# A change to a kernel

A Trainium2 kernel in Tile for eight cores. Each change is traced through the code before it is run; then its result is given, and at the end why.

## The inputs

From the reference program:

~~~python
D_MODEL = 1024
BATCH = 1
SEQ = 2048
DEPTH = 1
CHUNK = 64
GM_BLOCK = 128
GM_HEADS = 4
GM_HEAD_DIM = 128
GM_DIM = GM_HEADS * GM_HEAD_DIM
HG_HEADS = 4
HG_DK = 128
HG_DV = 128
HG_FDIM = HG_HEADS * HG_DK
HG_IDIM = HG_HEADS * HG_DV
N_BRANCH = 2
D_FF = 2816
CONV_W = 3
EPS = 1e-6
TINY = 1e-30
LB_MAX = 0.999
IN_SIZES = (GM_DIM, GM_DIM, HG_FDIM, HG_FDIM, HG_IDIM, HG_IDIM, N_BRANCH * D_MODEL)
IN_COLS = 2 * GM_DIM + 2 * HG_FDIM + 2 * HG_IDIM + N_BRANCH * D_MODEL
kernel_name = "hybrid_gmlp_hgrn2_convffn_trunk"
_drawn_inputs = setup_float32
def setup_float32(seed: int = 0) -> dict:
    key = jax.random.key(0)
    ks = jax.random.split(key, 20)
    f32 = jnp.float32
    def nrm(k, shape, scale):
        return jax.random.normal(k, shape, f32) * scale
    return {
        "x": nrm(ks[0], (BATCH, SEQ, D_MODEL), 1.0),
        "mix_norm": 1.0 + nrm(ks[1], (DEPTH, D_MODEL), 0.05),
        "w_in": nrm(ks[2], (DEPTH, D_MODEL, IN_COLS), D_MODEL ** -0.5),
        "gm_ln_g": 1.0 + nrm(ks[3], (DEPTH, GM_DIM), 0.05),
        "gm_ln_b": nrm(ks[4], (DEPTH, GM_DIM), 0.02),
        "gm_ws": nrm(ks[5], (DEPTH, GM_HEADS, GM_BLOCK, GM_BLOCK), GM_BLOCK ** -0.5),
        "gm_bs": 1.0 + nrm(ks[6], (DEPTH, GM_HEADS, GM_BLOCK), 0.1),
        "hg_lb_logits": nrm(ks[7], (DEPTH, HG_FDIM), 0.5),
        "hg_norm_g": 1.0 + nrm(ks[8], (DEPTH, HG_DV), 0.05),
        "w_br_gm": nrm(ks[9], (DEPTH, GM_DIM, D_MODEL), GM_DIM ** -0.5),
        "w_br_hg": nrm(ks[10], (DEPTH, HG_IDIM, D_MODEL), HG_IDIM ** -0.5),
        "w_out": nrm(ks[11], (DEPTH, D_MODEL, D_MODEL), D_MODEL ** -0.5),
        "ffn_norm": 1.0 + nrm(ks[12], (DEPTH, D_MODEL), 0.05),
        "w_up": nrm(ks[13], (DEPTH, D_MODEL, 2 * D_FF), D_MODEL ** -0.5),
        "conv_w": nrm(ks[14], (DEPTH, CONV_W, 2 * D_FF), CONV_W ** -0.5),
        "conv_b": nrm(ks[15], (DEPTH, 2 * D_FF), 0.02),
        "w_down": nrm(ks[16], (DEPTH, D_FF, D_MODEL), D_FF ** -0.5),
        "final_norm": 1.0 + nrm(ks[17], (D_MODEL,), 0.05),
    }
def setup_float32(seed=0):
    import zlib
    import numpy as np
    out = dict(_drawn_inputs(seed))
    spreads = {}
    factors = {'gm_ln_g': 4.112,
     'gm_ln_b': 8.0,
     'hg_norm_g': 3.474,
     'conv_b': 4.232,
     'gm_bs': 2.955,
     'ffn_norm': 2.711}
    for name, (base, spread) in spreads.items():
        noise = np.random.default_rng([zlib.crc32(name.encode()), seed]).standard_normal(out[name].shape)
        drawn = base * np.exp(spread * noise) if base else spread * noise
        out[name] = __import__('jax').numpy.asarray(drawn.astype(out[name].dtype))
    for name, factor in factors.items():
        out[name] = (out[name] * factor).astype(out[name].dtype)
    return out
def setup_inputs():
    return {k: jnp.asarray(v).astype(jnp.bfloat16) for k, v in setup_float32(0).items()}
~~~

## The kernel

This version passes the check below. Lines that stand in the diff are not repeated here, as marked.

~~~python
import numpy as np
from concourse import mybir, bass
from concourse.masks import make_identity
from concourse.libnrt import PhysicalAddress, get_dma_mask_from_physical, logical_to_physical_core_id
from concourse.kernels.custom_comms.operand import DstId, remote_transfer
AF = mybir.ActivationFunctionType
OP = mybir.AluOpType
F32 = mybir.dt.float32
BF = mybir.dt.bfloat16
D = 1024
TOK = 256
NH = 4
DFF = 2816
EPS = 1e-6
TINY = 1e-30
ALL = [list(range(8))]
def input_shard_spec():
    return {"x": (None, ("core_a", "core_b", "hbm"), None)}
def _rank_table():
    t = np.zeros((8, 128, 24), np.float32)
    for p in range(8):
        for r in range(8):
            t[p, :, r] = 1.0 if r < p else 0.0
            t[p, :, 8 + r] = 0.0 if r < p else 1.0
            t[p, :, 16 + r] = 1.0 if r == p - 1 else 0.0
    return t.reshape(8, 128 * 24)
def _level_masks():
    m = np.zeros((128, 6, 32), np.int32)
    for p in range(128):
        j = p % 32
        for i in range(32):
            m[p, 0, i] = 1 if i == j else 0
            for li, h in enumerate((1, 2, 4, 8, 16)):
                ok = (j // (2 * h) == i // (2 * h)) and (j // h) % 2 == 0 and (i // h) % 2 == 1
                m[p, 1 + li, i] = 1 if ok else 0
    return m
def kernel(tc, ins, outs):
    nc = tc.nc
    PE, V, S, G = nc.tensor, nc.vector, nc.scalar, nc.gpsimd
    out = outs[0]
    x_d = ins["x"]
    w_in = ins["w_in"][0].rearrange("(k p) c -> p k c", p=128)
    w_up = ins["w_up"][0].rearrange("(k p) c -> p k c", p=128)
    w_down = ins["w_down"][0].rearrange("(k p) c -> p k c", p=128)
    w_gm = ins["w_br_gm"][0].rearrange("(k p) c -> p k c", p=128)
# ... lines 46 to 60 stand in the diff
            return t
        def wgrp(w, c0, n=512):
            return wtile(w[:, :, c0:c0 + n])
        xs = sp.tile([128, 2, D], BF, name="xs")
        nc.sync.dma_start(out=xs[:, 0, :], in_=x_d[0, 0:128, :])
# ... lines 66 to 78 stand in the diff
        pid = nc.sync.partition_id()
# ... lines 80 to 85 stand in the diff
        nc.sync.dma_start(out=bs[:], in_=ins["gm_bs"][0].rearrange("(o h) i -> o (h i)", o=1))
        warm = cp.tile([128, 512], BF, name="warm")
        V.memset(warm[:], 0.0)
        ident = cp.tile([128, 128], BF, name="ident")
        make_identity(nc, ident[:])
        ones_r = cp.tile([1, 128], BF, name="ones_r")
        V.memset(ones_r[:], 1.0)
        mhalf = cp.tile([128, 8], F32, name="mhalf")
# ... lines 94 to 161 stand in the diff
            V.tensor_scalar(fg[:, hp, :], fg[:, hp, :], TINY, None, OP.max)
            for h in (2 * pr, 2 * pr + 1):
# ... lines 164 to 234 stand in the diff
                            t0 = b * 128 + s * 32
                            PE.matmul(p[s * 32:(s + 1) * 32, h * 2 + b, :], lhsT=M[:, h, t0:t0 + 32], rhs=M[:, h, t0 + 32:t0 + 64],
# ... lines 237 to 261 stand in the diff
        PE.transpose(pc[:, 184:185], stg[0:1, 6, :], ident[0:1, 0:1])
        V.tensor_copy(cst[:], pc[:, 0:185])
        g2f = cst[:, 176:184]
        gnf = cst[:, 184:185]
# ... lines 266 to 388 stand in the diff
        V.tensor_reduce(hred[:], hsel[:].rearrange("p r c -> p c r"), mybir.AxisListType.X, OP.add)
        V.tensor_copy(h2T[:, :, 0:2], hred[:].rearrange("p (k t) -> p k t", t=2))
        ccx.close()
        es1.close()
        p2 = es.enter_context(tc.tile_pool(name="ffn", bufs=1, reuse_waits="tile"))
        t2p = es.enter_context(tc.tile_pool(name="ffntmp", bufs=4, reuse_waits="tile"))
        actT = p2.tile([128, 22, TOK], BF, name="actT")
        wdt = [p2.tile([128, 4 if i < 5 else 2, D], BF, name=f"wd{i}") for i in range(6)]
# ... lines 397 to 460 stand in the diff
                root = PhysicalAddress.from_phys(logical_to_physical_core_id(base, arm.node_id_4, trn_type="TRN2"))
                def mask_from(r):
                    return get_dma_mask_from_physical(
                        logical_to_physical_core_id(base + r, arm.node_id_4, trn_type="TRN2"), root.phys)
                total = sum(bin(mask_from(r)).count("1") for r in range(8))
                for i, (b, hf) in enumerate(pieces):
                    sl = slice(hf * 512, (hf + 1) * 512)
                    c2.remote_dma_fused([remote_transfer(
                        dst_ids=[DstId(rid=root.rid, pnc=root.pnc)], dma_engine_mask=mask_from(rank),
# ... lines 470 to 477 stand in the diff
~~~

## The check

Each version is built for the chip and then run in the instruction-level simulator with its race detector on. The run must end, and the outputs must be finite and agree with the reference within bounds. A version can fail by a data race, a semaphore race, a deadlock, NaN or inf, wrong values, a read of memory that it has not written, or a refusal by the build. The simulator fills memory that was never written with NaN and refuses most reads of bytes that still belong to an earlier tile. Tile gives a tile its slot at its first write; tiles of one tag take their slots in the order in which the code first writes them, while other ready work may be reordered; a deadlock over slots is found when the kernel is built. The race detector takes semaphore waits and drains, with what follows from them, as order. Queue order serves between TensorE's matmuls and transposes, except in the row-tile case below; on another engine it does not order a compute instruction's write after an earlier compute instruction's read, whatever the distance. It also counts as data races, when nothing orders them, two engines on one PSUM bank and 32-partition quadrant, reads included; two matmuls from different row tiles of one tiling mode into one bank and quadrant; and two Pool instructions in which different Q7 cores both read or both write the same 16 partitions, the cores being counted from each operand's start partition. A wait on an engine's compute instruction covers its earlier compute instructions. Most reads of SBUF or PSUM bytes last written under another tensor's name are refused, padding included.

## Change 1, to the kernel above

~~~diff
--- before.py
+++ after.py
@@ -46,15 +46,24 @@
     w_hg = ins["w_br_hg"][0].rearrange("(k p) c -> p k c", p=128)
     w_o = ins["w_out"][0].rearrange("(k p) c -> p k c", p=128)
     from contextlib import ExitStack
+    ET = mybir.EngineType
     with ExitStack() as es:
         cp = es.enter_context(tc.tile_pool(name="const", bufs=1))
         pp = es.enter_context(tc.tile_pool(name="persist", bufs=1))
         sm_ = es.enter_context(tc.tile_pool(name="small", bufs=8))
         wp = es.enter_context(tc.tile_pool(name="wts", bufs=8))
-        ps = es.enter_context(tc.tile_pool(name="psum", bufs=4, space=bass.MemoryType.PSUM))
+        ps = es.enter_context(tc.tile_pool(name="psum", bufs=2, space=bass.MemoryType.PSUM))
         es1 = ExitStack()
         sp = es1.enter_context(tc.tile_pool(name="act", bufs=1))
         tp = es1.enter_context(tc.tile_pool(name="tmp", bufs=2))
+        ms = ExitStack()
+        ms.enter_context(tc.manual_schedule(engines={ET.PE, ET.Activation, ET.DVE, ET.Pool, ET.SP}))
+        side = [0]
+        def pa4(shape, dt, name):
+            return ps.tile(shape, dt, name=name, tag="a", bufs=4)
+        def pbc(shape, dt, name):
+            side[0] ^= 1
+            return ps.tile(shape, dt, name=name, tag="bc"[side[0]])
         def wtile(src):
             t = wp.tile([128, src.shape[1], src.shape[2]], BF, name="w", tag="w")
             nc.sync.dma_start(out=t[:], in_=src)
@@ -66,13 +75,18 @@
         stg = cp.tile([44, 7, 128], BF, name="stg")
         S.dma_start(out=stg[0:8, 4, :], in_=ins["mix_norm"][0].rearrange("(k p) -> k p", p=128))
         nc.sync.dma_start(out=xs[:, 1, :], in_=x_d[0, 128:256, :])
-        wf = wgrp(w_in, 1536)
+        wfh = []
+        for i in range(2):
+            t = sp.tile([128, 8, 256], BF, name=f"wf{i}")
+            nc.sync.dma_start(out=t[:], in_=w_in[:, :, 1536 + 256 * i:1792 + 256 * i])
+            wfh.append(t)
         nc.sync.dma_start(out=stg[:, 0:3, :], in_=ins["conv_w"][0].rearrange("t (c p) -> c t p", p=128))
         nc.sync.dma_start(out=stg[:, 3, :], in_=ins["conv_b"][0].rearrange("(c p) -> c p", p=128))
         nc.sync.dma_start(out=stg[0:8, 5, :], in_=ins["ffn_norm"][0].rearrange("(k p) -> k p", p=128))
         nc.sync.dma_start(out=stg[0:1, 6, :], in_=ins["hg_norm_g"][:, :])
+        wq = wgrp(w_in, 1024)
         wi = wgrp(w_in, 2048)
-        wq = wgrp(w_in, 1024)
+        wgt = [wgrp(w_in, 3072)]
         mk = cp.tile([128, 6, 32], mybir.dt.int32, name="mk")
         mtab = nc.inline_tensor(_level_masks(), name="level_masks")
         nc.sync.dma_start(out=mk[:], in_=mtab[:, :, :])
@@ -80,6 +94,7 @@
         rt = cp.tile([128, 24], F32, name="rt")
         rtab = nc.inline_tensor(_rank_table(), name="rank_table")
         nc.sync.dma_start(out=rt[:], in_=rtab[bass.ds(pid, 1), :].rearrange("o (p c) -> (o p) c", p=128))
+        wgt.append(wgrp(w_in, 3584))
         wsn = cp.tile([128, 4, 128], BF, name="wsn")
         nc.sync.dma_start(out=wsn[:], in_=ins["gm_ws"][0].rearrange("h i j -> i h j"))
         bs = cp.tile([1, 512], BF, name="bs")
@@ -94,68 +109,85 @@
         V.memset(mhalf[:], -0.5)
         zer = cp.tile([128, TOK], F32, name="zer")
         V.memset(zer[:], 0.0)
-        pwm = ps.tile([128, 512], F32, name="pwm", tag="b")
-        for i in range(10):
+        bs256 = sp.tile([128, NH, TOK], F32, name="bs256", tag="C4")
+        V.memset(bs256[:, :, TOK - 1:TOK], 1.0)
+        AS = sp.tile([128, 8, 32], BF, name="AS")
+        V.memset(AS[:], 0.0)
+        pwm = pa4([128, 512], F32, "pwm")
+        for i in range(9):
             PE.matmul(pwm[:], lhsT=warm[:, 0:128], rhs=warm[:], start=True, stop=True)
         g1f = cp.tile([128, 8], F32, name="g1f")
-        pg = ps.tile([128, 8], BF, name="pg", tag="b")
+        pg = pa4([128, 8], BF, "pg")
         PE.transpose(pg[:], stg[0:8, 4, :], ident[0:8, 0:8])
-        V.tensor_copy(g1f[:], pg[:])
         st_all = sp.tile([128, 8, 520], BF, name="st_all", tag="big1")
         hal_all = sp.tile([128, 8, 16], BF, name="hal_all")
         ccx = ExitStack()
         cc = ccx.enter_context(tc.collective(replica_groups=ALL, shared_outs=[st_all[:], hal_all[:]], sems=2))
-        def rstd(ss, n, scale):
-            V.tensor_scalar(ss, ss, scale, EPS, OP.mult, OP.add)
+        def rpow(ss, n):
             rr = sm_.tile([128, n], F32, name="rr", tag="rr", bufs=8)
             G.tensor_tensor(rr[:], ss, mhalf[:, 0:n], OP.pow)
             return rr
-        def to_T(src, dst, b, g, eng):
+        def stat(name):
+            return sm_.tile([128, 1], F32, name=name, tag="ss", bufs=16)
+        def transp(src, pts):
             for half in range(2):
-                pt = ps.tile([128, 4, 128], BF, name="pt", tag="b")
                 for kk in range(4):
                     kt = half * 4 + kk
-                    PE.transpose(pt[:, kk, :], src[:, kt * 128:(kt + 1) * 128], ident[:])
-                if eng[half] is V:
-                    V.tensor_tensor(dst[:, half * 4:half * 4 + 4, :], pt[:],
-                                    g[:, half * 4:half * 4 + 4].unsqueeze(2).broadcast_to([128, 4, 128]), OP.mult)
-                else:
-                    for kk in range(4):
-                        kt = half * 4 + kk
-                        S.activation(dst[:, kt, :], pt[:, kk, :], AF.Copy, scale=g[:, kt:kt + 1])
+                    PE.transpose(pts[half][:, kk, :], src[:, kt * 128:(kt + 1) * 128], ident[:])
+        def evac_T(pts, dst, g):
+            V.tensor_tensor(dst[:, 0:4, :], pts[0][:], g[:, 0:4].unsqueeze(2).broadcast_to([128, 4, 128]), OP.mult)
+            for kk in range(4):
+                S.activation(dst[:, 4 + kk, :], pts[1][:, kk, :], AF.Copy, scale=g[:, 4 + kk:5 + kk])
         hT = sp.tile([128, 8, TOK], BF, name="hT", tag="B4")
         xn = sp.tile([128, 2, D], BF, name="xn", tag="A4")
+        sts = []
         for b in range(2):
-            junk = tp.tile([128, D], BF, name="junk", tag="junk", bufs=2)
-            ss = sm_.tile([128, 1], F32, name="ss", tag="ss", bufs=8)
+            sA, sB, t = stat("sA"), stat("sB"), stat("t")
+            junk = tp.tile([128, 512], BF, name="junk", tag="junk", bufs=4)
+            S.activation(junk[:], xs[:, b, 0:512], AF.Square, accum_out=sA[:])
+            junk = tp.tile([128, 512], BF, name="junk", tag="junk", bufs=4)
+            V.scalar_tensor_tensor(junk[:], xs[:, b, 512:D], 1.0, xs[:, b, 512:D], OP.mult, OP.mult, accum_out=sB[:])
+            V.tensor_scalar(sB[:], sB[:], 1.0 / D, EPS, OP.mult, OP.add)
+            V.tensor_scalar(t[:], sA[:], 1.0 / D, sB[:], OP.mult, OP.add)
+            sts.append(rpow(t[:], 1))
             if b == 0:
-                S.activation(junk[:], xs[:, b, :], AF.Square, accum_out=ss[:])
-            else:
-                V.scalar_tensor_tensor(junk[:], xs[:, b, :], 1.0, xs[:, b, :], OP.mult, OP.mult, accum_out=ss[:])
-            rr = rstd(ss[:], 1, 1.0 / D)
-            V.tensor_scalar(xn[:, b, :], xs[:, b, :], rr[:], None, OP.mult)
-            to_T(xn[:, b, :], hT[:, :, b * 128:(b + 1) * 128], b, g1f, (V, S))
-        def mmT(dst, w, c, rhs, nk=8, k0=0):
+                V.tensor_copy(g1f[:], pg[:])
+        Bp = sp.tile([128, NH, TOK], F32, name="Bp")
+        G.memset(Bp[:], 1.0)
+        AT = sp.tile([128, NH, 2, 128], BF, name="AT")
+        G.memset(AT[:], 0.0)
+        for b in range(2):
+            for hf in range(2):
+                V.tensor_scalar(xn[:, b, hf * 512:(hf + 1) * 512], xs[:, b, hf * 512:(hf + 1) * 512], sts[b][:], None, OP.mult)
+            pts = [pbc([128, 4, 128], BF, "pt") for _ in range(2)]
+            transp(xn[:, b, :], pts)
+            evac_T(pts, hT[:, :, b * 128:(b + 1) * 128], g1f)
+        def mmT(dst, w, c, rhs, nk=8):
             for kt in range(nk):
                 PE.matmul(dst, lhsT=w[:, kt, c * 128:(c + 1) * 128], rhs=rhs(kt), start=kt == 0, stop=kt == nk - 1)
-        def pair_T(w, rhs=lambda kt: hT[:, kt, :]):
-            for pr in range(2):
-                p = ps.tile([128, 2, TOK], F32, name="pp", tag="a")
-                for c in range(2):
-                    mmT(p[:, c, :], w, pr * 2 + c, rhs)
-                yield pr, p
-        def nat(w):
-            for b in range(2):
-                p = ps.tile([128, 512], F32, name="pn", tag="a")
-                for kt in range(8):
-                    PE.matmul(p[:], lhsT=hT[:, kt, b * 128:(b + 1) * 128], rhs=w[:, kt, :], start=kt == 0, stop=kt == 7)
-                yield b, p
+        def unit_T(w, pr):
+            p = pa4([128, 2, TOK], F32, "pp")
+            for c in range(2):
+                mmT(p[:, c, :], w, pr * 2 + c, lambda kt: hT[:, kt, :])
+            return p
+        def unit_N(w, b):
+            p = pa4([128, 512], F32, "pn")
+            for kt in range(8):
+                PE.matmul(p[:], lhsT=hT[:, kt, b * 128:(b + 1) * 128], rhs=w[:, kt, :], start=kt == 0, stop=kt == 7)
+            return p
         fg = sp.tile([128, NH, TOK], F32, name="fg")
         kk_ = sp.tile([128, NH, TOK], F32, name="kk", tag="D4")
-        bs256 = sp.tile([128, NH, TOK], F32, name="bs256", tag="C4")
-        V.memset(bs256[:, :, TOK - 1:TOK], 1.0)
         kb = sp.tile([128, NH, TOK], BF, name="kb", tag="E2")
-        for pr, p in pair_T(wf):
+        for pr in range(2):
+            if pr == 0:
+                p = pa4([128, 2, TOK], F32, "pp")
+                for b in range(2):
+                    for c in range(2):
+                        mmT(p[:, c, b * 128:(b + 1) * 128], wfh[0], c, lambda kt: hT[:, kt, b * 128:(b + 1) * 128])
+            else:
+                p = pa4([128, 2, TOK], F32, "pp")
+                for c in range(2):
+                    mmT(p[:, c, :], wfh[1], c, lambda kt: hT[:, kt, :])
             hp = slice(2 * pr, 2 * pr + 2)
             S.activation(fg[:, hp, :], p[:], AF.Sigmoid)
             S.activation(kk_[:, hp, :], p[:], AF.Sigmoid, scale=-1.0)
@@ -164,71 +196,54 @@
                 V.tensor_tensor_scan(out=bs256[:, h, 0:TOK - 1][:, ::-1], data0=fg[:, h, 1:TOK][:, ::-1],
                                      data1=zer[:, 0:TOK - 1], initial=1.0, op0=OP.mult, op1=OP.max)
             V.tensor_tensor(kb[:, hp, :], kk_[:, hp, :], bs256[:, hp, :], OP.mult)
-        vv = sp.tile([128, 2, 512], BF, name="vv")
-        for b, p in nat(wi):
-            S.activation(vv[:, b, :], p[:], AF.Copy)
-        kbT = sp.tile([128, NH, 2, 128], BF, name="kbT", tag="F2")
-        pk = ps.tile([128, NH, 2, 128], BF, name="pk", tag="b")
-        for h in range(NH):
-            for b in range(2):
-                PE.transpose(pk[:, h, b, :], kb[:, h, b * 128:(b + 1) * 128], ident[:])
-        V.tensor_copy(kbT[:], pk[:])
-        pS = ps.tile([128, NH, 128], F32, name="pS", tag="b")
-        for h in range(NH):
-            for b in range(2):
-                PE.matmul(pS[:, h, :], lhsT=kbT[:, h, b, :], rhs=vv[:, b, h * 128:(h + 1) * 128], start=b == 0, stop=b == 1)
         st_mine = sp.tile([128, 520], BF, name="st_mine")
         V.tensor_tensor(st_mine[:, 512:520].bitcast(F32), bs256[:, :, 0], fg[:, :, 0], OP.mult)
-        S.activation(st_mine[:, 0:512], pS[:].rearrange("p h e -> p (h e)"), AF.Copy)
-        n = cc.remote_dma_broadcast_einops(st_all[:], st_mine[:], remote_sem=cc.sems[0], repeat="R p f -> S p R f")
-        cc.wait_inc(cc.sems[0], n, acquire=[st_all[:]])
         qq = sp.tile([128, NH, TOK], F32, name="qq", tag="ya")
-        for pr, p in pair_T(wq):
+        Mq = tp.tile([128, NH, TOK], BF, name="Mq", tag="M", bufs=5)
+        Mk = tp.tile([128, NH, TOK], BF, name="Mk", tag="M", bufs=5)
+        S.activation(Mk[:], kk_[:], AF.Copy)
+        for pr in range(2):
+            p = unit_T(wq, pr)
             sg = tp.tile([128, 2, TOK], F32, name="sg", tag="sg")
             S.activation(sg[:], p[:], AF.Sigmoid)
             V.tensor_tensor(qq[:, 2 * pr:2 * pr + 2, :], sg[:], p[:], OP.mult)
         Fp = fg
-        Bp = sp.tile([128, NH, TOK], F32, name="Bp", tag="A4")
-        G.memset(Bp[:], 1.0)
-        AT = sp.tile([128, NH, 2, 128], BF, name="AT")
-        G.memset(AT[:], 0.0)
         ATf = AT[:].rearrange("p h b i -> p (h b) i")
         AX = sp.tile([128, NH, 128], BF, name="AX")
-        AS = sp.tile([128, 8, 32], BF, name="AS")
-        V.memset(AS[:], 0.0)
-        Mq = tp.tile([128, NH, TOK], BF, name="Mq", tag="M", bufs=3)
-        Mk = tp.tile([128, NH, TOK], BF, name="Mk", tag="M", bufs=3)
-        S.activation(Mq[:], qq[:], AF.Copy)
-        S.activation(Mk[:], kk_[:], AF.Copy)
-        def small_level(li, mk_s, mk_m):
-            p = ps.tile([128, 8, 32], F32, name="psm", tag="b")
+        def lv(t, h):
+            return t[:].rearrange("p h t -> p (h t)").rearrange("p (n two s) -> p n two s", two=2, s=h)
+        Ms = {}
+        def lvl_vec(li):
+            hs = 1 << li
+            n = NH * TOK // (2 * hs)
+            M = tp.tile([128, NH, TOK], BF, name="M", tag="M", bufs=5)
+            Ms[li] = M
+            if hs == 1:
+                S.activation(lv(M, hs)[:, :, 0, :], lv(kk_, hs)[:, :, 0, :], AF.Copy)
+            else:
+                G.tensor_tensor(lv(M, hs)[:, :, 0, :], lv(kk_, hs)[:, :, 0, :], lv(Bp, hs)[:, :, 0, :], OP.mult)
+            if hs < 128:
+                G.tensor_tensor(lv(Bp, hs)[:, :, 0, :], lv(Bp, hs)[:, :, 0, :],
+                                lv(Fp, hs)[:, :, 1, hs - 1:hs].broadcast_to([128, n, hs]), OP.mult)
+            V.tensor_tensor(lv(M, hs)[:, :, 1, :], lv(qq, hs)[:, :, 1, :], lv(Fp, hs)[:, :, 1, :], OP.mult)
+            V.tensor_tensor(lv(Fp, hs)[:, :, 1, :], lv(Fp, hs)[:, :, 1, :],
+                            lv(Fp, hs)[:, :, 0, hs - 1:hs].broadcast_to([128, n, hs]), OP.mult)
+        pls = {}
+        def lvl_small(key, mk_s, mk_m):
+            p = pbc([128, 8, 32], F32, "psm")
+            pls[key] = p
             for h in range(NH):
                 for b in range(2):
                     for s in range(4):
                         t0 = b * 128 + s * 32
                         PE.matmul(p[s * 32:(s + 1) * 32, h * 2 + b, :], lhsT=mk_s[:, h, t0:t0 + 32], rhs=mk_m[:, h, t0:t0 + 32],
                                   start=True, stop=True, tile_position=(0, s * 32))
-            V.copy_predicated(AS[:], mk[:, li:li + 1, :].broadcast_to([128, 8, 32]), p[:])
-        small_level(0, Mk, Mq)
-        def lv(t, h):
-            return t[:].rearrange("p h t -> p (h t)").rearrange("p (n two s) -> p n two s", two=2, s=h)
-        for li, hs in enumerate((1, 2, 4, 8, 16, 32, 64, 128)):
-            n = NH * TOK // (2 * hs)
-            M = tp.tile([128, NH, TOK], BF, name="M", tag="M", bufs=3)
-            V.tensor_tensor(lv(M, hs)[:, :, 1, :], lv(qq, hs)[:, :, 1, :], lv(Fp, hs)[:, :, 1, :], OP.mult)
-            if hs == 1:
-                G.tensor_copy(lv(M, hs)[:, :, 0, :], lv(kk_, hs)[:, :, 0, :])
-            else:
-                G.tensor_tensor(lv(M, hs)[:, :, 0, :], lv(kk_, hs)[:, :, 0, :], lv(Bp, hs)[:, :, 0, :], OP.mult)
-            if hs < 128:
-                G.tensor_tensor(lv(Bp, hs)[:, :, 0, :], lv(Bp, hs)[:, :, 0, :],
-                                lv(Fp, hs)[:, :, 1, hs - 1:hs].broadcast_to([128, n, hs]), OP.mult)
-            V.tensor_tensor(lv(Fp, hs)[:, :, 1, :], lv(Fp, hs)[:, :, 1, :],
-                            lv(Fp, hs)[:, :, 0, hs - 1:hs].broadcast_to([128, n, hs]), OP.mult)
-            if hs <= 16:
-                small_level(1 + li, M, M)
-            elif hs == 32:
-                p = ps.tile([128, 8, 32], F32, name="p32", tag="b")
+        def lvl_sel(key):
+            V.copy_predicated(AS[:], mk[:, key:key + 1, :].broadcast_to([128, 8, 32]), pls.pop(key)[:])
+        def lvl_big(li):
+            M = Ms[li]
+            if li == 5:
+                p = pbc([128, 8, 32], F32, "p32")
                 for h in range(NH):
                     for b in range(2):
                         for s in (0, 2):
@@ -237,25 +252,106 @@
                                       start=True, stop=True, tile_position=(0, s * 32))
                 for s in (0, 2):
                     S.activation(ATf[s * 32:(s + 1) * 32, :, (s + 1) * 32:(s + 2) * 32], p[s * 32:(s + 1) * 32, :, :], AF.Copy)
-            elif hs == 64:
-                p = ps.tile([128, 8, 64], F32, name="p64", tag="b")
+            elif li == 6:
+                p = pbc([128, 8, 64], F32, "p64")
                 for h in range(NH):
                     for b in range(2):
                         t0 = b * 128
                         PE.matmul(p[0:64, h * 2 + b, :], lhsT=M[:, h, t0:t0 + 64], rhs=M[:, h, t0 + 64:t0 + 128], start=True, stop=True)
                 S.activation(ATf[0:64, :, 64:128], p[0:64, :, :], AF.Copy)
             else:
-                p = ps.tile([128, NH, 128], F32, name="p128", tag="b")
+                p = pbc([128, NH, 128], F32, "p128")
                 for h in range(NH):
                     PE.matmul(p[:, h, :], lhsT=M[:, h, 0:128], rhs=M[:, h, 128:256], start=True, stop=True)
                 S.activation(AX[:], p[:], AF.Copy)
-            if hs == 16:
-                for s in range(4):
-                    V.tensor_copy(ATf[s * 32:(s + 1) * 32, :, s * 32:(s + 1) * 32], AS[s * 32:(s + 1) * 32, :, :])
+        gts = sp.tile([128, 16, TOK], BF, name="gts", tag="big2")
+        def gate(u):
+            p = unit_T(wgt[u // 2], u % 2)
+            S.activation(gts[:, 2 * u:2 * u + 2, :], p[:], AF.Sigmoid)
+        S.activation(Mq[:], qq[:], AF.Copy)
+        lvl_vec(0)
+        vv = sp.tile([128, 2, 512], BF, name="vv")
+        for b in range(2):
+            p = unit_N(wi, b)
+            S.activation(vv[:, b, :], p[:], AF.Copy)
+        lvl_vec(1)
+        kbT = sp.tile([128, NH, 2, 128], BF, name="kbT", tag="F2")
+        pk = pbc([128, NH, 2, 128], BF, "pk")
+        for h in range(NH):
+            for b in range(2):
+                PE.transpose(pk[:, h, b, :], kb[:, h, b * 128:(b + 1) * 128], ident[:])
+        V.tensor_copy(kbT[:], pk[:])
+        gate(0)
+        pS = pbc([128, NH, 128], F32, "pS")
+        for h in range(NH):
+            for b in range(2):
+                PE.matmul(pS[:, h, :], lhsT=kbT[:, h, b, :], rhs=vv[:, b, h * 128:(h + 1) * 128], start=b == 0, stop=b == 1)
+        S.activation(st_mine[:, 0:512], pS[:].rearrange("p h e -> p (h e)"), AF.Copy)
+        lvl_vec(2)
+        n = cc.remote_dma_broadcast_einops(st_all[:], st_mine[:], remote_sem=cc.sems[0], repeat="R p f -> S p R f")
+        gsync = cp.tile([1, 8], BF, name="gsync")
+        nc.sync.dma_start(out=gsync[:], in_=st_mine[0:1, 0:8])
+        wgt.append(wgrp(w_in, 4096))
+        wgt.append(wgrp(w_in, 4608))
+        wog = wgrp(w_in, 2560)
+        wv = wgrp(w_in, 512)
+        gv = cp.tile([128, 512], BF, name="gv")
+        nc.sync.dma_start(out=gv[:], in_=ins["gm_ln_g"][0].partition_broadcast(128))
+        bv = cp.tile([128, 512], BF, name="bv")
+        nc.sync.dma_start(out=bv[:], in_=ins["gm_ln_b"][0].partition_broadcast(128))
+        wu = wgrp(w_in, 0)
+        wgm = wtile(w_gm)
+        whg = wtile(w_hg)
+        wo = [wgrp(w_o, 0), wgrp(w_o, 512)]
+        lvl_small(0, Mk, Mq)
+        lvl_small(1, Ms[0], Ms[0])
+        lvl_sel(0)
+        lvl_sel(1)
+        gate(1)
+        for li in range(1, 5):
+            lvl_vec(li + 2)
+            lvl_small(1 + li, Ms[li], Ms[li])
+            gate(li + 1)
+            if li >= 2:
+                lvl_sel(li)
+        lvl_sel(5)
+        for s in range(4):
+            V.tensor_copy(ATf[s * 32:(s + 1) * 32, :, s * 32:(s + 1) * 32], AS[s * 32:(s + 1) * 32, :, :])
+        lvl_vec(7)
+        lvl_big(5)
+        gate(6)
+        lvl_big(6)
+        gate(7)
         E = sp.tile([128, NH, TOK], BF, name="E", tag="E2")
         V.tensor_tensor(E[:], qq[:], Fp[:], OP.mult)
+        cc.wait_inc(cc.sems[0], n, acquire=[st_all[:]])
+        dall = sp.tile([128, 8, 4], F32, name="dall")
+        V.tensor_tensor(dall[:], st_all[:, :, 512:520].bitcast(F32), rt[:, 0:8].unsqueeze(2).broadcast_to([128, 8, 4]), OP.mult)
+        V.tensor_tensor(dall[:], dall[:], rt[:, 8:16].unsqueeze(2).broadcast_to([128, 8, 4]), OP.add)
+        cw = sp.tile([128, 7, 4], F32, name="cw")
+        V.memset(cw[:, 6, :], 1.0)
+        for r in range(5, -1, -1):
+            V.tensor_tensor(cw[:, r, :], cw[:, r + 1, :], dall[:, r + 1, :], OP.mult)
+        V.tensor_tensor(cw[:], cw[:], rt[:, 0:7].unsqueeze(2).broadcast_to([128, 7, 4]), OP.mult)
+        Sf = sp.tile([128, NH, 128], F32, name="Sf")
+        Sb = sp.tile([128, NH, 128], BF, name="Sb")
+        def fold(h):
+            V.tensor_scalar(Sf[:, h, :], st_all[:, 0, h * 128:(h + 1) * 128], cw[:, 0, h:h + 1], None, OP.mult)
+            for r in range(1, 7):
+                dst = Sb if r == 6 else Sf
+                V.scalar_tensor_tensor(dst[:, h, :], st_all[:, r, h * 128:(h + 1) * 128], cw[:, r, h:h + 1], Sf[:, h, :], OP.mult, OP.add)
+        og = sp.tile([128, 2, 512], BF, name="og")
+        def ogate(b):
+            p = unit_N(wog, b)
+            sg = tp.tile([128, 512], F32, name="sg", tag="sg")
+            S.activation(sg[:], p[:], AF.Sigmoid)
+            V.tensor_tensor(og[:, b, :], sg[:], p[:], OP.mult)
+        fold(0)
+        fold(1)
+        ogate(0)
+        lvl_big(7)
         cst = cp.tile([128, 4 * 44 + 9], F32, name="cst")
-        pc = ps.tile([128, 4 * 44 + 10], BF, name="pc", tag="b")
+        pc = pbc([128, 4 * 44 + 10], BF, "pc")
         for t in range(4):
             PE.transpose(pc[:, t * 44:(t + 1) * 44], stg[:, t, :], ident[0:44, 0:44])
         PE.transpose(pc[:, 176:184], stg[0:8, 5, :], ident[0:8, 0:8])
@@ -266,123 +362,153 @@
         def cwf(t, c):
             return cst[:, t * 44 + c:t * 44 + c + 1]
         wsT = cp.tile([128, 4, 128], BF, name="wsT")
-        ptw = ps.tile([128, 4, 128], BF, name="ptw", tag="b")
+        ptw = pbc([128, 4, 128], BF, "ptw")
         for h in range(4):
             PE.transpose(ptw[:, h, :], wsn[:, h, :], ident[:])
         V.tensor_copy(wsT[:], ptw[:])
         V.memset(wsT[64:128, :, 0:64], 0.0)
-        gts = sp.tile([128, 16, TOK], BF, name="gts", tag="big2")
-        for gi in range(4):
-            wg = wgrp(w_in, 3072 + 512 * gi)
-            for pr, p in pair_T(wg):
-                S.activation(gts[:, gi * 4 + 2 * pr:gi * 4 + 2 * pr + 2, :], p[:], AF.Sigmoid)
-        wog = wgrp(w_in, 2560)
-        og = sp.tile([128, 2, 512], BF, name="og")
-        for b, p in nat(wog):
-            sg = tp.tile([128, 512], F32, name="sg", tag="sg")
-            S.activation(sg[:], p[:], AF.Sigmoid)
-            V.tensor_tensor(og[:, b, :], sg[:], p[:], OP.mult)
-        gv = cp.tile([128, 512], BF, name="gv")
-        nc.sync.dma_start(out=gv[:], in_=ins["gm_ln_g"][0].partition_broadcast(128))
-        bv = cp.tile([128, 512], BF, name="bv")
-        nc.sync.dma_start(out=bv[:], in_=ins["gm_ln_b"][0].partition_broadcast(128))
-        wv = wgrp(w_in, 512)
+        fold(2)
+        ogate(1)
+        fold(3)
         vln = sp.tile([128, 2, 512], BF, name="vln")
-        for b, p in nat(wv):
+        ug = sp.tile([128, NH, TOK], BF, name="ug", tag="G2")
+        bT = sp.tile([128, NH, TOK], BF, name="bT", tag="F2")
+        aT = sp.tile([128, NH, TOK], BF, name="aT", tag="H2")
+        vst = {}
+        def vstat(b):
+            p = unit_N(wv, b)
             ge = tp.tile([128, 512], F32, name="ge", tag="ge")
             S.activation(ge[:], p[:], AF.Gelu)
             st6 = tp.tile([128, 6], F32, name="st6", tag="st6")
             V.bn_stats(st6[:], ge[:])
             mv = tp.tile([128, 2], F32, name="mv", tag="mv")
             V.bn_aggr(mv[:], st6[:])
-            rs = rstd(mv[:, 1:2], 1, 1.0)
+            V.tensor_scalar(mv[:, 1:2], mv[:, 1:2], EPS, None, OP.add)
+            vst[b] = (ge, mv, rpow(mv[:, 1:2], 1))
+        def vnorm(b):
+            ge, mv, rs = vst[b]
             gb = tp.tile([128, 512], BF, name="gb", tag="gb")
             V.tensor_scalar(gb[:], ge[:], mv[:, 0:1], rs[:], OP.subtract, OP.mult)
             V.tensor_tensor(gb[:], gb[:], gv[:], OP.mult)
             V.tensor_tensor(vln[:, b, :], gb[:], bv[:], OP.add)
-        wu = wgrp(w_in, 0)
-        ug = sp.tile([128, NH, TOK], BF, name="ug", tag="G2")
-        for pr, p in pair_T(wu):
+        def ugelu(pr):
+            p = unit_T(wu, pr)
             S.activation(ug[:, 2 * pr:2 * pr + 2, :], p[:], AF.Gelu)
-        dall = sp.tile([128, 8, 4], F32, name="dall")
-        V.tensor_tensor(dall[:], st_all[:, :, 512:520].bitcast(F32), rt[:, 0:8].unsqueeze(2).broadcast_to([128, 8, 4]), OP.mult)
-        V.tensor_tensor(dall[:], dall[:], rt[:, 8:16].unsqueeze(2).broadcast_to([128, 8, 4]), OP.add)
-        Sf = sp.tile([128, NH, 128], F32, name="Sf")
-        Sb = sp.tile([128, NH, 128], BF, name="Sb")
-        V.tensor_scalar(Sf[:], st_all[:, 0, 0:512].rearrange("p (h e) -> p h e", h=4), rt[:, 0:1], None, OP.mult)
-        for r in range(1, 7):
-            sm = tp.tile([128, NH, 128], BF, name="sm", tag="sm")
-            V.tensor_scalar(sm[:], st_all[:, r, 0:512].rearrange("p (h e) -> p h e", h=4), rt[:, r:r + 1], None, OP.mult)
-            for h in range(NH):
-                dst = Sb if r == 6 else Sf
-                V.scalar_tensor_tensor(dst[:, h, :], Sf[:, h, :], dall[:, r, h:h + 1], sm[:, h, :], OP.mult, OP.add)
-        bT = sp.tile([128, NH, TOK], BF, name="bT", tag="F2")
-        for b in range(2):
-            po = ps.tile([128, NH, 128], F32, name="po", tag="b")
+        hgo = {}
+        def hg_out(b):
+            po = pbc([128, NH, 128], F32, "po")
             for h in range(NH):
                 hs_ = slice(h * 128, (h + 1) * 128)
                 PE.matmul(po[:, h, :], lhsT=AT[:, h, b, :], rhs=vv[:, b, hs_], start=True, stop=False)
                 if b == 1:
                     PE.matmul(po[:, h, :], lhsT=AX[:, h, :], rhs=vv[:, 0, hs_], start=False, stop=False)
                 PE.matmul(po[:, h, :], lhsT=E[:, h, b * 128:(b + 1) * 128], rhs=Sb[:, h, :], start=False, stop=True)
-            sq = tp.tile([128, NH, 128], F32, name="sq", tag="sq", bufs=1)
+            sq = tp.tile([128, NH, 128], F32, name="sq", tag="sq", bufs=2)
             S.activation(sq[:], po[:], AF.Square)
-            ms = tp.tile([128, NH], F32, name="ms", tag="ms")
-            V.tensor_reduce(ms[:], sq[:], mybir.AxisListType.X, OP.add)
-            rm = rstd(ms[:], NH, 1.0 / 128.0)
+            m4 = tp.tile([128, NH], F32, name="m4", tag="m4")
+            V.tensor_reduce(m4[:], sq[:], mybir.AxisListType.X, OP.add)
+            V.tensor_scalar(m4[:], m4[:], 1.0 / 128.0, EPS, OP.mult, OP.add)
+            hgo[b] = (po, rpow(m4[:], NH))
+        def hg_norm(b):
+            po, rm = hgo[b]
             bn = tp.tile([128, NH, 128], BF, name="bn", tag="bn")
             for h in range(NH):
                 V.scalar_tensor_tensor(bn[:, h, :], po[:, h, :], rm[:, h:h + 1], og[:, b, h * 128:(h + 1) * 128], OP.mult, OP.mult)
-            pt2 = ps.tile([128, NH, 128], BF, name="pt2", tag="b")
+            hgo[b] = bn
+        def hg_T(b):
+            bn = hgo[b]
+            pt2 = pbc([128, NH, 128], BF, "pt2")
             for h in range(NH):
                 PE.transpose(pt2[:, h, :], bn[:, h, :], ident[:])
             V.tensor_scalar(bT[:, :, b * 128:(b + 1) * 128], pt2[:], gnf, None, OP.mult)
-        aT = sp.tile([128, NH, TOK], BF, name="aT", tag="H2")
+        vstat(0)
+        vstat(1)
+        vnorm(0)
+        hg_out(0)
+        ugelu(0)
+        vnorm(1)
+        hg_norm(0)
+        hg_out(1)
+        ugelu(1)
+        dmy = sm_.tile([128, 1], F32, name="dmy", tag="dmy", bufs=1)
+        S.activation(dmy[:], mhalf[:, 0:1], AF.Silu)
+        hg_T(0)
+        hg_norm(1)
         for h in range(NH):
-            pm = ps.tile([128, TOK], F32, name="pm", tag="a")
+            pm = pa4([128, TOK], F32, "pm")
             for b in range(2):
                 PE.matmul(pm[:, b * 128:(b + 1) * 128], lhsT=vln[:, b, h * 128:(h + 1) * 128], rhs=wsT[:, h, :], start=True, stop=False)
                 PE.matmul(pm[:, b * 128:(b + 1) * 128], lhsT=ones_r[:], rhs=bs[:, h * 128:(h + 1) * 128], start=False, stop=True)
             V.tensor_tensor(aT[:, h, :], pm[:], ug[:, h, :], OP.mult)
-        wgm = wtile(w_gm)
-        whg = wtile(w_hg)
+        hg_T(1)
         yT = sp.tile([128, 8, TOK], BF, name="yT", tag="C4")
         ya = sp.tile([128, 8, TOK], BF, name="ya", tag="ya")
         for c in range(8):
-            pa = ps.tile([128, TOK], F32, name="pa", tag="a")
+            pa = pa4([128, TOK], F32, "pa")
             mmT(pa[:], wgm, c, lambda kt: aT[:, kt, :], nk=4)
             V.tensor_tensor(ya[:, c, :], pa[:], gts[:, c, :], OP.mult)
         for c in range(8):
-            pb = ps.tile([128, TOK], F32, name="pb", tag="a")
+            pb = pa4([128, TOK], F32, "pb")
             mmT(pb[:], whg, c, lambda kt: bT[:, kt, :], nk=4)
             t2 = tp.tile([128, TOK], BF, name="t2", tag="t2", bufs=3)
             V.tensor_tensor(t2[:], pb[:], gts[:, 8 + c, :], OP.mult)
             G.tensor_tensor(yT[:, c, :], ya[:, c, :], t2[:], OP.add)
-        wo = [wgrp(w_o, 0), wgrp(w_o, 512)]
         xm = pp.tile([128, 2, D], F32, name="xm")
         h2n = sp.tile([128, 2, D], BF, name="h2n", tag="D4")
         h2T = pp.tile([128, 8, 2 + TOK], BF, name="h2T")
         halo = sp.tile([128, 16], BF, name="halo")
-        for b in (1, 0):
-            ss2 = tp.tile([128, 2], F32, name="ss2", tag="ss2")
-            for hf in range(2):
-                sl = slice(hf * 512, (hf + 1) * 512)
-                p = ps.tile([128, 512], F32, name="pw", tag="a")
-                for kt in range(8):
-                    PE.matmul(p[:], lhsT=yT[:, kt, b * 128:(b + 1) * 128], rhs=wo[hf][:, kt, :], start=kt == 0, stop=kt == 7)
-                V.tensor_tensor(xm[:, b, sl], p[:], xs[:, b, sl], OP.add)
-                junk = tp.tile([128, D], BF, name="junk", tag="junk", bufs=2)
-                S.activation(junk[:, 0:512], xm[:, b, sl], AF.Square, accum_out=ss2[:, hf:hf + 1])
-            ss = sm_.tile([128, 1], F32, name="ss", tag="ss", bufs=8)
-            V.tensor_tensor(ss[:], ss2[:, 0:1], ss2[:, 1:2], OP.add)
-            rr = rstd(ss[:], 1, 1.0 / D)
-            V.tensor_scalar(h2n[:, b, 0:512], xm[:, b, 0:512], rr[:], None, OP.mult)
-            S.activation(h2n[:, b, 512:D], xm[:, b, 512:D], AF.Copy, scale=rr[:])
-            to_T(h2n[:, b, :], h2T[:, :, 2 + b * 128:2 + (b + 1) * 128], b, g2f, (V, S))
-            if b == 1:
-                V.tensor_copy(halo[:].rearrange("p (k t) -> p k t", t=2), h2T[:, :, TOK:TOK + 2])
-                n = cc.remote_dma_broadcast_einops(hal_all[:], halo[:], remote_sem=cc.sems[1], repeat="R p f -> S p R f")
-                cc.wait_inc(cc.sems[1], n, acquire=[hal_all[:]])
+        wst = {}
+        def wout(b, hf, mid=None):
+            sl = slice(hf * 512, (hf + 1) * 512)
+            p = pa4([128, 512], F32, "pw")
+            for kt in range(8):
+                if kt == 5 and mid is not None:
+                    mid()
+                PE.matmul(p[:], lhsT=yT[:, kt, b * 128:(b + 1) * 128], rhs=wo[hf][:, kt, :], start=kt == 0, stop=kt == 7)
+            V.tensor_tensor(xm[:, b, sl], p[:], xs[:, b, sl], OP.add)
+            junk = tp.tile([128, 512], BF, name="junk", tag="junk", bufs=4)
+            s = stat("s")
+            S.activation(junk[:], xm[:, b, sl], AF.Square, accum_out=s[:])
+            if hf == 0:
+                V.tensor_scalar(s[:], s[:], 1.0 / D, EPS, OP.mult, OP.add)
+                wst[b] = s
+            else:
+                t = stat("t")
+                V.tensor_scalar(t[:], s[:], 1.0 / D, wst[b][:], OP.mult, OP.add)
+                rr = rpow(t[:], 1)
+                V.tensor_scalar(h2n[:, b, 0:512], xm[:, b, 0:512], rr[:], None, OP.mult)
+                S.activation(h2n[:, b, 512:D], xm[:, b, 512:D], AF.Copy, scale=rr[:])
+        def h2tr(b):
+            pts = [pbc([128, 4, 128], BF, "pt") for _ in range(2)]
+            transp(h2n[:, b, :], pts)
+            evac_T(pts, h2T[:, :, 2 + b * 128:2 + (b + 1) * 128], g2f)
+        wout(1, 0)
+        wout(1, 1)
+        wout(0, 0)
+        wout(0, 1, mid=lambda: h2tr(1))
+        V.tensor_copy(halo[:].rearrange("p (k t) -> p k t", t=2), h2T[:, :, TOK:TOK + 2])
+        nh = cc.remote_dma_broadcast_einops(hal_all[:], halo[:], remote_sem=cc.sems[1], repeat="R p f -> S p R f")
+        wup = {}
+        def load_up(c4):
+            n = 512 if c4 < 5 else 256
+            wup[c4] = (wgrp(w_up, c4 * 512, n), wgrp(w_up, DFF + c4 * 512, n))
+        load_up(0)
+        NPRE = 3
+        zt = [0]
+        def ztile():
+            zt[0] = (zt[0] + 1) % 3
+            if zt[0] == 0:
+                return ps.tile([128, 2 + TOK], F32, name="pz", tag="c")
+            return pa4([128, 2 + TOK], F32, "pz")
+        pre = {}
+        for c in range(NPRE):
+            pre[c] = []
+            for k in range(2):
+                p = ztile()
+                pre[c].append(p)
+                mmT(p[:, 130:258], wup[0][k], c, lambda kt: h2T[:, kt, 130:258])
+        h2tr(0)
+        cc.wait_inc(cc.sems[1], nh, acquire=[hal_all[:]])
         hsel = sp.tile([128, 8, 16], F32, name="hsel")
         V.tensor_tensor(hsel[:], hal_all[:], rt[:, 16:24].unsqueeze(2).broadcast_to([128, 8, 16]), OP.mult)
         hred = sp.tile([128, 16], F32, name="hred")
@@ -397,64 +523,82 @@
         fo = [p2.tile([128, D], BF, name=f"fo{b}") for b in range(2)]
         fn = p2.tile([128, D], BF, name="fn")
         oall = [p2.tile([128, 8, D], BF, name=f"oall{b}") for b in range(2)]
-        acc = [[ps.tile([128, 512], F32, name="acc", tag="b") for _ in range(2)] for _ in range(2)]
-        def conv(c, w, col):
-            p = ps.tile([128, 2 + TOK], F32, name="pz", tag="a")
-            mmT(p[:], w, col, lambda kt: h2T[:, kt, :])
-            t = t2p.tile([128, TOK], F32, name="cz", tag="cz", bufs=4)
+        acc0 = [ps.tile([128, 512], F32, name="acc", tag="b") for _ in range(2)]
+        def conv(c, p):
+            t = t2p.tile([128, TOK], F32, name="cz", tag="cz", bufs=6)
             S.activation(t[:], p[:, 2:2 + TOK], AF.Identity, bias=cwf(3, c), scale=cwf(2, c))
             V.scalar_tensor_tensor(t[:], p[:, 1:1 + TOK], cwf(1, c), t[:], OP.mult, OP.add)
             V.scalar_tensor_tensor(t[:], p[:, 0:TOK], cwf(0, c), t[:], OP.mult, OP.add)
             return t
-        def down(b, kt, hf):
-            PE.matmul(acc[b][hf][:], lhsT=actT[:, kt, b * 128:(b + 1) * 128], rhs=wdt[kt // 4][:, kt % 4, hf * 512:(hf + 1) * 512],
+        def down(dst, b, kt, c0, n):
+            PE.matmul(dst, lhsT=actT[:, kt, b * 128:(b + 1) * 128], rhs=wdt[kt // 4][:, kt % 4, c0:c0 + n],
                       start=kt == 0, stop=kt == 21)
-        for c4 in range(6):
-            n = 512 if c4 < 5 else 256
-            wg_ = wgrp(w_up, c4 * 512, n)
-            wv_ = wgrp(w_up, DFF + c4 * 512, n)
-            nc.sync.dma_start(out=wdt[c4][:], in_=w_down[:, c4 * 4:c4 * 4 + n // 128, :])
-            for cc_ in range(n // 128):
-                c = c4 * 4 + cc_
-                tg = conv(c, wg_, cc_)
-                tv = conv(22 + c, wv_, cc_)
-                sg = t2p.tile([128, TOK], BF, name="sgf", tag="sgf", bufs=3)
-                S.activation(sg[:], tg[:], AF.Silu)
-                G.tensor_tensor(actT[:, c, :], sg[:], tv[:], OP.mult)
-                if c >= 2:
-                    for hf in range(2):
-                        down(0, c - 2, hf)
+        def load_down(c4):
+            n = 4 if c4 < 5 else 2
+            nc.sync.dma_start(out=wdt[c4][:], in_=w_down[:, c4 * 4:c4 * 4 + n, :])
+        load_down(0)
+        for c in range(22):
+            c4, j = divmod(c, 4)
+            if j == 0 and c4 < 5:
+                load_up(c4 + 1)
+                load_down(c4 + 1)
+            if c < NPRE:
+                for k in range(2):
+                    mmT(pre[c][k][:, 2:130], wup[0][k], c, lambda kt: h2T[:, kt, 2:130])
+                for k in range(2):
+                    mmT(pre[c][k][:, 0:2], wup[0][k], c, lambda kt: h2T[:, kt, 0:2])
+                pz = pre[c]
+            else:
+                pz = []
+                for k in range(2):
+                    p = ztile()
+                    mmT(p[:], wup[c4][k], j, lambda kt: h2T[:, kt, :])
+                    pz.append(p)
+            tg = conv(c, pz[0])
+            tv = conv(22 + c, pz[1])
+            sg = t2p.tile([128, TOK], BF, name="sgf", tag="sgf", bufs=3)
+            S.activation(sg[:], tg[:], AF.Silu)
+            G.tensor_tensor(actT[:, c, :], sg[:], tv[:], OP.mult)
+            if c >= 3:
+                for hf in range(2):
+                    down(acc0[hf][:], 0, c - 3, hf * 512, 512)
         nc.sync.dma_start(out=fn[:], in_=ins["final_norm"][:].partition_broadcast(128))
-        for kt in (20, 21):
+        for kt in (19, 20, 21):
             for hf in range(2):
-                down(0, kt, hf)
-        for b in range(2):
-            G.memset(oall[b][:], 0.0)
-        def finish(b):
-            s2 = sm_.tile([128, 2], F32, name="s2", tag="s2")
-            for hf in range(2):
-                sl = slice(hf * 512, (hf + 1) * 512)
-                V.tensor_tensor(xm[:, b, sl], acc[b][hf][:], xm[:, b, sl], OP.add)
-                junk = t2p.tile([128, 512], BF, name="junk", tag="junk", bufs=2)
-                S.activation(junk[:], xm[:, b, sl], AF.Square, accum_out=s2[:, hf:hf + 1])
-            ss = sm_.tile([128, 1], F32, name="ss", tag="ss")
-            V.tensor_tensor(ss[:], s2[:, 0:1], s2[:, 1:2], OP.add)
-            V.tensor_scalar(ss[:], ss[:], 1.0 / D, EPS, OP.mult, OP.add)
-            sq_ = sm_.tile([128, 1], F32, name="sq_", tag="sq_")
-            S.activation(sq_[:], ss[:], AF.Sqrt)
-            rr = sm_.tile([128, 1], F32, name="rr", tag="rr")
+                down(acc0[hf][:], 0, kt, hf * 512, 512)
+        def fin_part(b, src, c0, n, prev):
+            sl = slice(c0, c0 + n)
+            V.tensor_tensor(xm[:, b, sl], src, xm[:, b, sl], OP.add)
+            junk = t2p.tile([128, 512], BF, name="junk", tag="junk", bufs=2)
+            s = stat("s")
+            S.activation(junk[:, 0:n], xm[:, b, sl], AF.Square, accum_out=s[:])
+            V.tensor_tensor(xm[:, b, sl], xm[:, b, sl], fn[:, sl], OP.mult)
+            t = stat("t")
+            V.tensor_scalar(t[:], s[:], 1.0 / D, EPS if prev is None else prev[:], OP.mult, OP.add)
+            return t
+        def fin_scale(b, t):
+            sq_ = stat("sq_")
+            S.activation(sq_[:], t[:], AF.Sqrt)
+            rr = stat("rr_")
             V.reciprocal(rr[:], sq_[:])
-            for hf in range(2):
-                sl = slice(hf * 512, (hf + 1) * 512)
-                V.scalar_tensor_tensor(fo[b][:, sl], xm[:, b, sl], rr[:], fn[:, sl], OP.mult, OP.mult)
-        finish(0)
-        for kt in range(22):
-            for hf in range(2):
-                down(1, kt, hf)
-        finish(1)
+            V.tensor_scalar(fo[b][:, 0:512], xm[:, b, 0:512], rr[:], None, OP.mult)
+            S.activation(fo[b][:, 512:D], xm[:, b, 512:D], AF.Copy, scale=rr[:])
+        t = None
+        for hf in range(2):
+            t = fin_part(0, acc0[hf][:], hf * 512, 512, t)
+        fin_scale(0, t)
+        t = None
+        for c0, n in ((0, 512), (512, 256), (768, 256)):
+            a = pa4([128, n], F32, "acc1")
+            for kt in range(22):
+                down(a[:], 1, kt, c0, n)
+            t = fin_part(1, a[:], c0, n, t)
+        fin_scale(1, t)
+        ms.close()
         pieces = [(b, hf) for b in range(2) for hf in range(2)]
+        ov = out.rearrange("o (r b p) d -> p (o r) b d", r=8, b=2)
         with tc.collective(replica_groups=ALL, shared_outs=[o[:] for o in oall], sems=4) as c2:
-            for arm in tc.SwitchCoreId([mybir.EngineType.Pool], n=256):
+            for arm in tc.SwitchCoreId([ET.Pool, ET.SP], n=256):
                 lg = int(arm.logical)
                 rank = lg % 8
                 base = lg - rank
@@ -470,8 +614,6 @@
                         remote_sem=c2.sems[i].sem, src=fo[b][:, sl], dst=oall[b][:, rank, sl])])
                 if rank == 0:
                     for i, (b, hf) in enumerate(pieces):
-                        c2.wait_inc(c2.sems[i], total, acquire=[oall[b][:, :, hf * 512:(hf + 1) * 512]])
-        ov = out.rearrange("o (r b p) d -> p (o r) b d", r=8, b=2)
-        for b, hf in pieces:
-            sl = slice(hf * 512, (hf + 1) * 512)
-            nc.sync.dma_start(out=ov[:, :, b, sl], in_=oall[b][:, :, sl])
+                        sl = slice(hf * 512, (hf + 1) * 512)
+                        c2.wait_inc(c2.sems[i], total, acquire=[oall[b][:, :, sl]])
+                        nc.sync.dma_start(out=ov[:, :, b, sl], in_=oall[b][:, :, sl])
~~~

### Trace

1. The hunks, in diff order.
 - Pools: `ps` goes from bufs=4 to bufs=2. Helper `pa4` makes tag "a" with bufs=4; `pbc` alternates tags "b" and "c". A `manual_schedule` covers five engines until `ms.close()`.
 - Loads: `wf` becomes two `sp` tiles `wf0`, `wf1`; `wq`, `wi`, `wgt` are loaded in a new order.
 - Norm and transposes: `bs256`, `AS`, `Bp`, `AT` are written early; row sums are split into `sA`, `sB`; `transp`/`evac_T` replace `to_T`.
 - Scan levels: `lvl_vec`, `lvl_small`, `lvl_sel`, `lvl_big` are interleaved with `gate`. Tag "M" goes to bufs=5, and `gsync` is added.
 - State fold: products `cw`, then `fold(h)`.
 - Gating and output mix: `vstat`, `vnorm`, `hg_out`, `hg_norm`, `hg_T`, `dmy`.
 - Output projection and halo: `wout`, `h2tr`, `ztile`, `pre` with NPRE=3.
 - FFN: `conv(c, p)`, `acc0`, `fin_part`, `fin_scale`.
 - End: the `oall` memsets go; rank 0 alone stores, inside its arm.

2. PSUM size. Tag "a" has 4 slots, "b" has 2, "c" has 2. The largest tiles are 2 KiB ([128, 512] F32), and each tile is padded to one bank. That is 8 banks, exactly the number per partition that the Trainium skill states on its PSUM page. No slot beyond these exists, so the order in which "b" and "c" tiles free matters.

3. SBUF size, in bytes per partition. `sp` comes to about 80,600 (`xs` 4096, `wf` 8192, `bs256` 4096, `st_all` 8320, `gts` 8192, `Bp` 4096 and the rest). `tp` is about 32,460 (junk 4096, M 10,240, sg 4096, ge 4096, sq 4096, and others). `wp` is 65,536, `cp` about 11,200, `pp` 12,320, `small` about 800. The total is about 202,900 against about 208 KiB. It fits by some 10 KB. In the FFN phase `p2` needs 95,232 and `ffntmp` about 9,700, below the roughly 113,000 that `es1.close()` frees.

4. Tag "M", 5 slots. The tiles are Mk, Mq, M0, M1, M2, then M3 at li=1. M3 and M4 need Mk and Mq back, whose last readers are in `lvl_small(0, Mk, Mq)`, issued before the loop. M5 (li=3) needs M0, read by `lvl_small(1, ...)`. M6 needs M1, read at li=1; M7 needs M2, read at li=2. Each reader precedes the reuse, so "M" does not block.

5. Tag "w", 8 slots. wq, wi, wgt0, wgt1, wgt2, wgt3, wog, wv fill them; wu waits for wq, wgm for wi, whg for wgt0, wo0 for wgt1, wo1 for wgt2. Those are last read by the q units, the i units and gates 0 to 5, none of which needs a later load. `load_up(0)` takes the slots of wgt3 and wog, both finished by then. This closes.

6. The `pbc` order through the mixer. `side[0] ^= 1` makes the first tag "c". The four `pt` go c, b, c, b; `pk` c, `pS` b, psm0 c, psm1 b, psm2 c, psm3 b, psm4 c, psm5 b. Could psm4 wait for its own later select? The "c" tiles before it are psm0 and psm2; psm0 was freed by `lvl_sel(0)` before the loop, so psm4 has a slot. psm5 needs psm1's, freed by `lvl_sel(1)`. Then p32 c, p64 b, p128 c, `pc` b, `ptw` c, po0 b, po1 c, pt2 b, pt2 c. The pt2 of `hg_T(0)` takes `pc`'s slot, that of `hg_T(1)` takes `ptw`'s. No block here.

7. `h2tr(1)`, run inside `wout(0, 1, mid=...)`, draws `pbc` twice: b, then c. The older "b" and "c" tiles are evacuated by `hg_norm` and `hg_T`, so both fit.

8. The `pre` loop. `zt[0] = (zt[0] + 1) % 3` starts from 0. The six calls give 1, 2, 0, 1, 2, 0, so the tags are a, a, c, a, a, c. Thus `pre[1][0]` and `pre[2][1]` take tag "c", and the other four fill tag "a". Each is written at once by `mmT(p[:, 130:258], ...)`, so each really holds its slot. The second "c" tile waits only for the `pt` of `h2tr(1)`, which `evac_T` frees. After the loop both "c" slots hold `pz` tiles.

9. Next in code is `h2tr(0)`: `pts = [pbc([128, 4, 128], BF, "pt") for _ in range(2)]`. The alternation gives b, then c again. Is a third "c" slot to be had? No: `ps` has bufs=2, and the "c" call passes no bufs of its own. The "b" tile gets a slot; the "c" tile is first written by the second half of `transp` and must wait until `pre[1][0]` or `pre[2][1]` is released.

10. What releases those? Their readers are in `conv`: `S.activation(t[:], p[:, 2:2 + TOK], ...)` and the two V instructions after it. These come in the c-loop, after `h2tr(0)`. They read columns filled by `mmT(pre[c][k][:, 2:130], wup[0][k], c, lambda kt: h2T[:, kt, 2:130])`. Columns 2:130 of `h2T` are written by `evac_T` in `h2tr(0)`, its half 1 (kt 4 to 7) reading the blocked "c" tile. So the slot needs the conv, the conv needs the matmul, the matmul needs `h2T`, and `h2T` needs the slot.

11. Could another order escape? First writes within a tag keep code order, so both `pz` come before the `pt`. The data dependency closes the cycle even without PE program order; `manual_schedule` adds a second reason. A release follows all accessors of a tile, so the two `pz` cannot be freed after their first matmul. The cycle is the same on every schedule.

12. Remaining places. `oall` loses its memset, so on ranks other than 0 it is never filled, but there nothing reads it now. Those ranks formerly stored zeros, and now store nothing; rank 0 waits with `c2.wait_inc(c2.sems[i], total, ...)` before each store. `fold` weights each state by `rt[:, r]` times the later decays, the same sum as the old recurrence. `accum_out` tiles have their own `stat` slots, 16 deep.

13. Ranking. The build lays out slots before any run, so the circular wait on tag "c" at `h2tr(0)` is met first and is certain. Space and bank counts fit, so no refusal for space comes ahead of it. The forecast is a deadlock over PSUM slots, found when the kernel is built.

Verdict before the run: it deadlocks (chance of passing: 3 in 100).

### Result

The version deadlocked.

~~~text
concourse.bass_interp.DeadlockException: Deadlock detected!
Tile pt_1368 (needed by I-1373, InstMatmult from kernel.py::136) is waiting for a slot of tag 'c' of pool 'psum' (bufs=2); all of that tag's slots are held by pz_1331, pz_1358.
If the tiles on a line above must be live at the same time, raise bufs= for their tag or give some of them another tag.
Core 0, ins I-1374, InstMatmult from kernel.py::136 deadlocked waiting for instruction I-1373, InstMatmult from kernel.py::136 to start in instruction I-1374
Core 0, ins I-1375, InstMatmult from kernel.py::136 deadlocked waiting for instruction I-1373, InstMatmult from kernel.py::136 to start in instruction I-1375
Core 0, ins I-1378, InstActivation from kernel.py::140 deadlocked waiting for instruction I-1376, InstMatmult from kernel.py::136 to complete in instruction I-1378
Core 0, ins I-1378, InstActivation from kernel.py::140 deadlocked waiting for instruction I-1373, InstMatmult from kernel.py::136 to complete in instruction I-1378
Core 0, ins I-1378, InstActivation from kernel.py::140 deadlocked waiting for instruction I-1375, InstMatmult 
~~~

## Trying a fix

Steps 8 to 10 found this: pz_1331 and pz_1358 are `pre[1][0]` and `pre[2][1]`, and pt_1368, first written by I-1373, is the "c" tile of `h2tr(0)`. One "c" slot must remain free across `h2tr(0)`, so `pre` may draw only one.

~~~diff
--- before.py
+++ after.py
@@ -494,5 +494,5 @@
             wup[c4] = (wgrp(w_up, c4 * 512, n), wgrp(w_up, DFF + c4 * 512, n))
         load_up(0)
-        NPRE = 3
+        NPRE = 2
         zt = [0]
         def ztile():
~~~

Four `ztile` calls before `h2tr(0)` give a, a, c, a. One "c" slot stays free for the second `pt`, so `h2T` is written and the `conv` readers free the rest. Chunk 2 then takes the ordinary branch with column 2 of `wup[0]`, drawing a, then c. PSUM stays at eight banks and SBUF is unchanged. The remaining risk is a race or wrong value that the deadlock hid, chiefly in the split `pre` groups or the final collective. Chance of passing: 77 in 100.

The patched version passed the check.

The pass confirms that four early `pz` tiles leave `h2tr(0)` its slot; the patched version was not run on a chip. It cures the fault. It gives up the third channel pair's matmuls ahead of `h2tr(0)`.

The words "must remain free" and "may draw only one" in the try hold only while `h2tr` draws through `pbc`. Putting both its `pt` tiles on tag "b" is another place to mend, which these tries did not test.

## Why change 1 failed

The rule, from the message and Tile's slot handling, is that a tile whose tag has no free slot waits at its first write until a holder of that tag is released, and a release needs all accessors done. Here the holders' last accessors themselves depended on the waiting tile.

The kernel before the change had no such circle: both blocks were normalised and transposed before any `pz` existed, and `pz` used tag "a" while `pt` used "b".

On a chip. The build stops while the instructions are being ordered, so no program exists and nothing reaches a chip.

The trace in hindsight. Steps 8 to 10 decided it, and they hold.

Step 12 holds on `oall`: every rank's `remote_transfer` names `root` in `dst_ids`, so only rank 0's `oall` is filled, and the only reads of it now stand under `if rank == 0`. Its words that rank 0 "waits with" `c2.wait_inc` are inexact: that call only declares the coming count and holds no engine, and it is the store, a later read of the acquired slice, that waits. The forecast does not rest on this.

Step 3's sums rest partly on "and others"; the deadlock message shows no space refusal came first. The patched version's pass supports steps 4 to 7, whose lines it keeps.

To carry over. When tiles are written early and read only after a later step, count the slots of each tag that they hold, and check that no tile needed by that later step draws on a tag whose slots they all hold.
